# A change to a kernel

A Trainium2 kernel in raw Bass. Each change is traced through the code before it is run; then its result is given, and at the end why.

## The inputs

From the reference program:

~~~python
D_MODEL = 1024
BATCH = 1
SEQ = 512
DEPTH = 4
N_MIXERS = 3
EXPAND = 2
D_INNER = EXPAND * D_MODEL
POOL_WINDOWS = (2, 4, 8, 16)
N_POOL_GROUPS = len(POOL_WINDOWS)
POOL_GROUP = D_INNER // N_POOL_GROUPS
CONV_WIDTH = 3
N_HEADS = 16
QK_NOPE_DIM = 128
QK_ROPE_DIM = 64
V_HEAD_DIM = D_INNER // N_HEADS
Q_LORA_RANK = 384
KV_LORA_RANK = 256
MLA_IN_DIM = Q_LORA_RANK + KV_LORA_RANK + QK_ROPE_DIM + D_INNER
ATTN_SCALE = (QK_NOPE_DIM + QK_ROPE_DIM) ** -0.5
ROPE_BASE = 10000.0
Q_BLOCK = 128
NORM_EPS = 1e-6
MAX_POS_OFFSET = 1024
N_POOL = (DEPTH + 2) // 3
N_CONV = (DEPTH + 1) // 3
N_MLA = DEPTH // 3
DEPTH_2 = 1
HEAD_DIM = 64
SWA_HEADS = 4
SWA_KV_HEADS = 2
SWA_WINDOW = 128
SWA_BLOCK = 128
MOBA_HEADS = 4
MOBA_BLOCK = 256
MOBA_TOPK = 3
MOBA_QCHUNK = 64
DN_HEADS = 4
DN_HEAD_DIM = 128
DN_CONV = 4
DN_CHUNK = 64
D_FF = 2816
FFN_CONV = 3
NEG_INF = -1e30
SWA_Q = SWA_HEADS * HEAD_DIM
SWA_KV = SWA_KV_HEADS * HEAD_DIM
MOBA_W = MOBA_HEADS * HEAD_DIM
def setup_inputs(seed=0):
    out = dict(first_inputs(seed))
    for name, value in second_inputs(seed + 1).items():
        if name != "x":
            out[name + "_2"] = value
    return out
def setup_inputs(seed=0):
    import zlib
    import numpy as np
    out = dict(_drawn_inputs(seed))
    spreads = {}
    factors = {'mla_norm': 8.0,
     'mla_q_norm': 8.0,
     'mla_kv_norm': 8.0,
     'swa_sinks_2': 64.0,
     'ffn_conv_b_2': 3.436}
    for name, (base, spread) in spreads.items():
        noise = np.random.default_rng([zlib.crc32(name.encode()), seed]).standard_normal(out[name].shape)
        drawn = base * np.exp(spread * noise) if base else spread * noise
        out[name] = __import__('jax').numpy.asarray(drawn.astype(out[name].dtype))
    for name, factor in factors.items():
        out[name] = (out[name] * factor).astype(out[name].dtype)
    return out
~~~

## The kernel

This version passes the check below. Parts that the changes do not touch are left out, as marked.

~~~python
import concourse.bass as bass
import concourse.mybir as mybir
from contextlib import ExitStack
F32 = mybir.dt.float32
F32R = mybir.dt.float32r
I32 = mybir.dt.int32
ALU = mybir.AluOpType
ACT = mybir.ActivationFunctionType
AX = mybir.AxisListType
P = 128
S = 512
D = 1024
DI = 2048
DT = D // P
# ... lines 15 to 20 left out
SCALE = (128 + 64) ** -0.5
# ... lines 22 to 24 left out
TOGETHER = 3
GROUPED = ("pool0", "mixer", "ffn")
FIRST_HIS = (2, 2, 2, 2, 1, 1, 1, 1)
LEVELS = 6
CHUNK = 64
# ... lines 30 to 32 left out
RING = 4
BANKS = 4
# ... lines 35 to 45 left out
CONSTS = {}
# ... lines 47 to 49 left out
    CONSTS[_name] = _at
    _at += _n
NCONSTS = _at
# ... lines 53 to 60 left out
    tiles, units, held = [], 0, 0
# ... lines 62 to 69 left out
        for blk in range(4 if p == 0 else 2 if p < HEAD_PAIRS - 1 else 0):
# ... lines 71 to 75 left out
class Count:
    def __init__(self, start=0):
        self.n, self.i, self.per = start, None, 0
    def up(self, by=1):
        self.n += by
        return self.now()
    def now(self, ahead=0):
        return self.n + ahead if self.i is None else self.i * self.per + (self.n + ahead)
    def enter(self, i, per):
        self.i, self.per, self.first = i, per, self.n
    def leave(self, times):
        assert self.n == self.first + self.per, (self.n, self.first, self.per)
        self.n, self.i = self.first + self.per * times, None
# ... lines 89 to 92 left out
        self.made = 0
# ... lines 94 to 100 left out
OUT_ORDER = (0, 1, 2, 4, 5, 6, 7, 3)
# ... lines 102 to 110 stand in the diff
    pe = each("ssk") + each("ssq") + ["rowt"] + each("bb") + each("bg") + each("vt") + each("kt") + each("g1") + each("g2")
    pe += each("x1") + each("bg2")
# ... lines 113 to 116 left out
    act += each("edt") + each("vb") + each("kd") + each("xc") + each("egl", "eg")
    for l in range(1, LEVELS):
# ... lines 119 to 173 stand in the diff
        self.times, self.pers, self.loop = times, pers, eng.Fori(0, times)
    def __enter__(self):
        i = self.loop.__enter__()
        for c, per in self.pers.items():
# ... lines 178 to 187 left out
    per = {"pool0": 2 * IT + 2 * IT + IT + 4 * DT, "conv": 8 * IT + 4 * DT, "mla": 2 * 22 + UP_UNITS + 4 * DT,
           "final": 0, "mixer": 2 * 27 + 2 * DT, "ffn": 2 * 2 * FT + 6 * DT}
    per["pool1"] = per["pool0"]
    return sum(per[p] for p in phases) + RING
def program(nc, x_in, stream, params_in, consts_in, consts2_in, pos_in, out, phases):
    ctx = ExitStack()
    with ctx:
        def sb(name, shape, dt=F32, on=ctx):
            return on.enter_context(nc.sbuf_tensor(name, shape, dt))
        def sem(name):
            return ctx.enter_context(nc.semaphore(name))
        params = sb("params_sb", [P, NPARAMS])
        consts = sb("consts_sb", [P, NCONSTS])
        ones = sb("ones", [P, P])
        small = sb("small", [P, 16])
        gain_both = sb("gain_both", [P, DT])
        warm = sb("warm", [P, 1])
# ... lines 205 to 211 left out
        v_tok = sb("v_tok", [P, 4, 3, P], F32, late)
        late.close()
        late = ExitStack()
        probs = sb("probs", [P, 3, 2, S], F32, late)
        osq = sb("osq", [P, 2, 4, P], F32, late)
        probs_t = sb("probs_t", [P, 2, 2, S], F32, late)
# ... lines 218 to 226 left out
        w_hi = sb("w_hi", [P, RING, S], F32R)
        w_lo = sb("w_lo", [P, RING, S], F32R)
# ... lines 229 to 231 left out
        rstd = sb("rstd", [P, S])
        std = sb("std", [P, S])
# ... lines 234 to 238 left out
        r_final = prod
# ... lines 240 to 283 left out
        mixed = sb("mixed", [P, DT, S], F32, over)
        kb, decay = mixed[:, 0:4, :], mixed[:, 4:8, :]
        zc = sb("zc", [P, 4, S], F32, over)
        qf = sb("qf", [P, 4, S], F32, over)
# ... lines 288 to 290 left out
        a_kv = sb("a_kv", [P, 2, S], F32, over)
        b_v = sb("b_v", [P, 2, S], F32, over)
# ... lines 293 to 295 left out
        vf = sb("vf", [P, 4, S], F32, over)
        b_q = sb("b_q", [P, 2, S], F32, over)
        b_k = sb("b_k", [P, 2, S], F32, over)
        xt = sb("xt", [P, 4, 4, CHUNK], F32, over)
# ... lines 300 to 303 left out
        vbeta = sb("vbeta", [P, 4, 4, P], F32, over)
        kdec = sb("kdec", [P, 4, 4, P], F32, over)
        state = sb("state", [P, 4, P], F32, over)
        vnew = sb("vnew", [P, S], F32, over)
        consts2 = sb("consts2_sb", [P, NCONSTS2], F32, over)
        cpad = sb("cpad", [P, 4 + S], F32, over)
        cols = sb("cols", [P, 4, 68], F32, over)
        rc = sb("rc", [P, 16], F32, over)
# ... lines 312 to 314 left out
        absy, rn = std, raw
        bias_a = cy.rearrange("p a (h k) -> p (a h) k", k=2 * P)
        egl = sb("egl", [P, 4, 8], F32, over)
        soft = sb("soft", [P, 2, 3, 2], F32, over)
# ... lines 319 to 321 left out
        proj = ctx.enter_context(nc.psum_tensor("proj", [P, BANKS, S], F32))
        aux = ctx.enter_context(nc.psum_tensor("aux", [P, 4, S], F32))
# ... lines 324 to 328 left out
        stage_free = sem("stage_free")
        hi_done = sem("hi_done")
        slot_free = sem("slot_free")
        taken = sem("taken")
# ... lines 333 to 335 left out
        ssum_done = sem("ssum_done")
# ... lines 337 to 342 stand in the diff
        silu_done = sem("silu_done")
# ... lines 344 to 357 left out
        turned = sem("turned")
# ... lines 359 to 373 left out
        pair_scaled = sem("pair_scaled")
        gated = sem("gated")
        x_scaled = sem("x_scaled")
        mix_pe, mix_dve, mix_act = sem("mix_pe"), sem("mix_dve"), sem("mix_act")
        PE_STEP, DVE_STEP, ACT_STEP = (Steps(names) for names in mixer_steps())
        def banks(i):
            return proj[:, i, :] if i < BANKS else aux[:, i - BANKS, :]
        def blocks_of(ap):
            return ap.rearrange("p (b k) -> p b k", k=P)
        def level(l):
            return consts2[:, l * CHUNK:l * CHUNK + CHUNK].unsqueeze(1).broadcast_to([P, 4, CHUNK])
        def head_bank(h, i):
            return (aux if i == 0 else proj)[:, h, :]
        def compact(ap):
            return ap[:, 0:4 * CHUNK].rearrange("p (b k) -> p b k", k=CHUNK)
# ... lines 389 to 392 left out
        def within_of(h):
            return compact(kf[:, h, :])
        def pair_of(k):
            tl, qb = k // 4, k % 4
# ... lines 397 to 403 stand in the diff
            w = pair_of(k)[3]
            return bias_a[:, head, 2 * P - w:] if k < 8 else bias_b[:, head, 4 * P - w:]
        block = ctx.enter_context(nc.Block())
        def par(name, f):
            at = f + PARAMS[name]
            return params[:, bass.ds(at, 1)]
        def con(name, n=1, at=0):
            return consts[:, CONSTS[name] + at:CONSTS[name] + at + n]
# ... lines 412 to 436 left out
        MAXIMUM, BIAS, SUM, INVERSE = range(4)
# ... lines 438 to 466 left out
        def _(pool):
# ... lines 468 to 486 left out
            for p in range(HEAD_PAIRS):
# ... lines 488 to 496 left out
                for i in range(n[2]):
                    lo(0, n[0] + n[1] + i, first)
# ... lines 499 to 512 stand in the diff
                                       zc[:, :, blk * P:blk * P + P], ALU.mult).then_inc(gated, 1)
            lo_units(n, units - n)
        @block.tensor
        def _(pe):
# ... lines 517 to 545 left out
            def of_mixed(k):
                return act_h[:, OUT_ORDER[k], :], act_l[:, OUT_ORDER[k], :]
# ... lines 548 to 651 left out
                def turn(p, qb):
                    for h in (1, 0):
                        pe.wait_ge(probs2_done if h else probs_done, 4 * p + qb + 1)
                        for kb in range(qb + 1):
                            keys = slice(kb * P, kb * P + P)
                            mm = pe.transpose(score_banks(qb, S)[:, h, keys], pr[:, qb % 2, h, keys], con("ident", P))
                    mm.then_inc(turned, 1)
                def values(p, qb):
                    pe.wait_ge(pt_done, 4 * p + qb + 1)
                    if qb == 0:
                        pe.wait_ge(v_taken, 4 * (p // 2) + 4)
                        if p:
                            pe.wait_ge(og_done, 2 * p)
                        else:
                            pe.wait_ge(taken, tile.now() + BANKS)
                    for h in range(2):
                        of_head = slice((2 * (p % 2) + h) * P, (2 * (p % 2) + h) * P + P)
                        for kb in range(qb + 1):
                            mm = pe.matmul(proj[:, h, qb * P:qb * P + P], v_heads[:, p // 2 % 2, kb, of_head],
                                           pt[:, qb % 2, h, kb * P:kb * P + P], start=(kb == 0), stop=(kb == qb))
                    mm.then_inc(pv_done, 1)
# ... lines 673 to 742 left out
            def made(ins, name):
                ins.then_inc(mix_pe, 1)
                PE_STEP.next(name)
# ... lines 746 to 820 left out
            def inverse():
# ... lines 822 to 827 left out
                for l in range(1, LEVELS):
                    for h in HEADS:
                        if l == 1:
                            pe.wait_ge(mix_act, ACT_STEP["xc", h])
                            pe.wait_ge(mix_dve, DVE_STEP["qd", h])
                        else:
                            pe.wait_ge(mix_dve, DVE_STEP[f"xt{l - 1}", h])
                        made(per_chunk(h, 1, chunk_of(e_mat, h), chunk_of(x_mat, h)), (f"y{l}", h))
                    for h in HEADS:
                        pe.wait_ge(mix_act, ACT_STEP[f"yc{l}", h])
                        mm = per_chunk(h, 0, chunk_of(y_mat, h), chunk_of(xt, h))
# ... lines 839 to 855 stand in the diff
                    part = slice(64 * t, 64 * t + 64)
                    q, keys = (a_q[part, tl, :], a_kv[part, 0, :]) if tl < 2 else (b_q[part, tl - 2, :], b_k[part, tl - 2, :])
                    mm = pe.matmul(pair_scores(k)[:, t, :], q[:, qb * P:qb * P + P], keys[:, first:first + w],
# ... lines 859 to 875 stand in the diff
                toks = slice(c * CHUNK, c * CHUNK + CHUNK)
                if c:
# ... lines 878 to 907 stand in the diff
                if k < 0:
                    return
                tl, qb, first, w = pair_of(k)
                pe.wait_ge(mix_act, max(ACT_STEP["pc", k], ACT_STEP["oc", outputs_read]))
                if k:
                    pe.wait_ge(mix_act, ACT_STEP["mc", k - 1])
# ... lines 914 to 920 stand in the diff
                made(mm, ("pv", k))
            def output_sums(n, last_value):
                pe.wait_ge(mix_act, ACT_STEP["osq", n])
                if last_value >= 0:
# ... lines 925 to 980 stand in the diff
                    first_wait(k)
                    hi, lo = tiles_of(k)
                    for t in range(TOGETHER):
                        b = k * TOGETHER + t
                        if b % 4 == 0:
                            pe.wait_ge(stage_free, unit.now(1 + RING))
# ... lines 987 to 997 left out
            for n, ph in enumerate(phases):
# ... lines 999 to 1012 left out
                if ph == "mla":
                    latent_attention()
                    al.up(IT)
# ... lines 1016 to 1025 stand in the diff
                    project_out(FT, 6, al.n)
                    al.up(FT)
# ... lines 1028 to 1031 left out
                    two_sums[0] = two_norms(n)
# ... lines 1033 to 1038 stand in the diff
                    u = unit.n
                    pair = (u // 2) % 2
# ... lines 1041 to 1043 left out
                    act.wait_ge(loaded[pair], value)
                    act.wait_ge(slot_free, unit.now(1))
# ... lines 1046 to 1058 left out
            def operand_hi(f, gain, twice=False):
                act.activation(xh[:, f, :], x[:, f, :], ACT.Identity,
                               scale=gain_both[:, bass.ds(f, 1)] if twice else par(gain, f)).then_inc(xh_done, 1)
                hs.up()
# ... lines 1063 to 1079 stand in the diff
                        his(per_tile)
                        act.wait_ge(taken, tile.up() + BANKS)
# ... lines 1082 to 1195 left out
            def hybrid_mixer():
                act.dma_start(consts2[:, :], consts2_in).then_inc(consts2_loaded, 16)
                ins, convs = Count(), Count()
                def made(i, name):
                    i.then_inc(mix_act, 1)
                    act.wait_ge(mix_act, ACT_STEP.next(name))
# ... lines 1202 to 1280 left out
                for l in range(1, LEVELS):
# ... lines 1282 to 1284 left out
                    if l == 1:
                        act.wait_ge(consts2_loaded, 16)
                        act.wait_ge(mix_dve, DVE_STEP["e1", 3])
                    for i in range(2 * l - 2, 2 * l) if l <= BIASES // 2 else ():
# ... lines 1289 to 1291 left out
                            to, dist, slope = bias_b[:, i - 4, :], consts2[:, CONSTS2["dist"]:CONSTS2["dist"] + 4 * P], SLOPES_MOBA[i - 4]
# ... lines 1293 to 1305 stand in the diff
                    if k >= 2:
                        act.wait_ge(pair_scaled, k - 1)
                    for t in range(2):
                        e = act.activation(probs[:, k % 3, t, 0:w], pair_scores(k)[:, t, :], ACT.Exp, scale=-1.0,
                                           bias=soft[:, k % 2, 0, t:t + 1], accum_out=soft[:, k % 2, 1, t:t + 1])
                    if tl < 2:
                        for t in range(2):
                            sink = PARAMS["sinks"] + 2 * tl + t
                            e = act.activation(soft[:, k % 2, 2, t:t + 1], params[:, sink:sink + 1], ACT.Exp,
# ... lines 1315 to 1359 stand in the diff
                valued(PAIRS - 2)
                valued(PAIRS - 1)
                for k in range(4, DT):
                    act.wait_ge(mix_dve, DVE_STEP["on", k - 4])
# ... lines 1364 to 1442 left out
        def _(dve):
            unit, tile, step = Count(), Count(), Count()
            sqs, hs, stds, prods, als, silus, gates, xs = (Count() for _ in range(8))
            def link(ins):
                ins.then_inc(dve_step, 1)
                dve.wait_ge(dve_step, step.up())
# ... lines 1449 to 1469 left out
            def deviation(twice=False):
                if twice:
                    dve.scalar_tensor_tensor(ssum_gain[:, :], ssum[:, :], EPS, ssum_gain[:, :],
# ... lines 1473 to 1479 stand in the diff
                    return
                stds.up()
# ... lines 1482 to 1488 stand in the diff
                    link(dve.tensor_tensor(gain_both[:, :], params[:, PARAMS["final_norm"]:PARAMS["final_norm"] + DT],
# ... lines 1490 to 1663 left out
            def hybrid_mixer():
# ... lines 1665 to 1683 left out
                def made(ins, name):
                    ins.then_inc(mix_dve, 1)
                    dve.wait_ge(mix_dve, DVE_STEP.next(name))
# ... lines 1687 to 1725 left out
                made(dve.tensor_copy(cols[:, :, :], head_bank(0, 0)[:, 0:4 * 68].rearrange("p (b k) -> p b k", k=68)), "cols")
# ... lines 1727 to 1767 left out
                    made(dve.tensor_tensor(within_of(h), compact(head_bank(h, 0)), decay_of(h), ALU.mult), ("at", h))
# ... lines 1769 to 1774 left out
                for l in range(1, LEVELS):
# ... lines 1776 to 1779 left out
                    for h in HEADS:
                        dve.wait_ge(mix_pe, PE_STEP[f"p{l}", h])
                        if l < LEVELS - 1:
                            link(dve.tensor_tensor(x_mat[:, h, :, :], x_mat[:, h, :, :], compact(head_bank(h, 1)),
                                                   ALU.subtract))
# ... lines 1785 to 1791 stand in the diff
                    if k < 8:
                        link(dve.tensor_tensor(sums, sums, soft[:, k % 2, 2, :], ALU.add))
                    made(dve.reciprocal(sums, sums), ("rs", k))
                def maxima(k):
                    tl, w = k // 4, pair_of(k)[3]
                    dve.wait_ge(mix_pe, PE_STEP["s", k])
                    for t, head in enumerate(pair_heads(tl)):
                        scores = pair_scores(k)[:, t, :]
                        ins = dve.tensor_tensor_reduce(scores, scores, bias_of(k, head), -1.0,
                                                       less_sinks[:, 2 * tl + t:2 * tl + t + 1] if tl < 2 else 3e38,
                                                       ALU.add, ALU.min, soft[:, k % 2, 0, t:t + 1])
                    made(ins, ("mx", k))
                def lo_of_mixed(k):
                    als.up()
                    dve.wait_ge(ah_done, als.now())
                    dve.tensor_tensor(act_l[:, k, :], mixed[:, k, :], act_h[:, k, :].bitcast(F32),
                                      ALU.subtract).then_inc(al_done, 1)
                def scaled_x(f):
# ... lines 1810 to 1848 stand in the diff
                lo_of_mixed(7)
                lo_of_mixed(3)
            dve.memset(ssum[:, :], 0.0).then_inc(taken, BANKS)
            dve.memset(std[:, :], 0.0).then_inc(slot_free, RING)
            dve.wait_ge(taken, BANKS)
            dve.wait_ge(slot_free, RING)
# ... lines 1855 to 1948 left out
    def tile(w, cols, pad=None):
# ... lines 1950 to 2043 left out
    def put(name, v, at=0):
# ... lines 2045 to 2057 left out
    consts = np.zeros((P, NCONSTS), np.float32)
# ... lines 2059 to 2073 left out
    pc, cc = p % CHUNK, np.arange(CHUNK)[None, :]
# ... lines 2075 to 2102 left out
~~~

## The check

Each version is built for the chip and then run in the instruction-level simulator with its race detector on. The run must end, and the outputs must be finite and agree with the reference within bounds. A version can fail by a data race, a semaphore race, a deadlock, NaN or inf, wrong values, a read of memory that it has not written, or a refusal by the build. The simulator fills memory that was never written with NaN and refuses most reads of bytes that still belong to an earlier tile.

## Change 1, to the kernel above

~~~diff
--- before.py
+++ after.py
@@ -102,9 +102,9 @@
 BIASES = 8
 HEADS = range(4)
 CHUNKS = S // CHUNK
-PAIRS = 16
-SLOTS = ((0, 1), (2, 3), (4, 5), (6, 7), (8, 9), (10, 11), (12,), (13,))
-AFTER_STEPS = (14, 15)
+PAIRS = 2 * CHUNKS
+EARLY_OUT = 3
+SPARE_BANK = 0
 def mixer_steps():
     def each(*names):
         return [(n, h) for h in HEADS for n in names]
@@ -119,55 +119,40 @@
         pe += each(f"y{l}") + each(f"p{l}")
         dve += (each(f"e{l + 1}") if l < LEVELS - 1 else []) + each(f"xt{l}")
         act += each(f"yc{l}") + ([("fill", 2 * l - 2), ("fill", 2 * l - 1)] if l <= BIASES // 2 else [])
-    pe += each("wt")
-    act += each("nw")
-    for blk in range(4):
-        pe += [("av", blk)]
-        act += [("avc", blk)]
-    dve += ["rf"]
-    def scaled(k):
-        dve.append(("rs", k))
-    def maximum(k):
-        dve.append(("mx", k))
+    pe += [("s", 0)] + each("wt") + each("u") + [("s", 1), ("av", 0), ("av", 1), ("o", 0), ("su", 0), ("av", 2), ("av", 3)]
+    act += each("nw") + [("avc", 0), ("avc", 1), ("ex", 0), ("oc", 0), ("avc", 2), ("avc", 3), ("ex", 1)]
+    dve += [("mx", 0)] + each("uc") + [("mx", 1), ("st", 0), ("rs", 0)]
     def turned(k):
-        if k >= 0:
-            pe.append(("t", k))
-            act.append(("pc", k))
+        pe.append(("t", k))
+        act.append(("pc", k))
     def valued(k):
         if k >= 0:
             pe.append(("pv", k))
             act.append(("mc", k))
-    for c, slots in enumerate(SLOTS):
-        a, b = slots[0], slots[-1]
-        pe += [("s", a), ("nv", c)] + ([("s", b)] if b > a else [])
-        act += [("vn", c), ("ex", a)]
+    for c in range(1, CHUNKS):
+        a, b = 2 * c, 2 * c + 1
+        pe += [("s", a), ("nv", c), ("s", b)]
+        act += [("ex", a)]
         turned(a - 2)
         pe += [("o", c)] + ([("su", c)] if c < CHUNKS - 1 else [])
-        act += [("oc", c)] + ([("osq", c // 2)] if c % 2 else []) + ([("ex", b)] if b > a else [])
+        act += [("oc", c)] + ([("osq", c // 2)] if c % 2 else []) + [("ex", b)]
         valued(a - 3)
-        if b > a:
-            turned(b - 2)
-        if c % 2:
-            pe += [("osum", c // 2)]
-        if b > a:
-            valued(b - 3)
-        dve += ([("rs", a - 1)] if a else []) + [("mx", a)] + ([("rs", a), ("mx", b)] if b > a else [])
-        dve += [("st", c)] if c < CHUNKS - 1 else []
-    for k in AFTER_STEPS:
-        pe.append(("s", k))
-        act.append(("ex", k))
-        dve += [("rs", k - 1), ("mx", k)]
-        turned(k - 2)
-        valued(k - 3)
+        turned(b - 2)
+        if c % 2 == 0:
+            pe += [("osum", c // 2 - 1)]
+        valued(b - 3)
+        dve += [("rs", a - 1), ("vn", c), ("mx", a), ("mx", b)] + ([("st", c)] if c < CHUNKS - 1 else []) + [("rs", a)]
+    pe += [("osum", CHUNKS // 2 - 1)]
     act += ["osqrt"]
-    dve += [("rs", PAIRS - 1), "orc", "orn"] + each("on")
     turned(PAIRS - 2)
     valued(PAIRS - 3)
+    turned(PAIRS - 1)
     pe += ["ornt"]
-    turned(PAIRS - 1)
     valued(PAIRS - 2)
-    pe += each("ob")
+    pe += [("ob", 0), ("ob", 1)]
     valued(PAIRS - 1)
+    pe += [("ob", 2), ("ob", 3)]
+    dve += [("rs", PAIRS - 1), "scaled", "orc", "orn"] + each("on")
     return pe, dve, act
 class Rolled:
     def __init__(self, eng, times, pers):
@@ -337,6 +322,7 @@
         stat_done = sem("stat_done")
         both_done = sem("both_done")
         std_done = sem("std_done")
+        log_done = sem("log_done")
         prod_done = sem("prod_done")
         ah_done = sem("ah_done")
         al_done = sem("al_done")
@@ -397,7 +383,11 @@
             first = max(qb - 1, 0) if tl < 2 else 0
             return tl, qb, first * P, (qb + 1 - first) * P
         def pair_scores(k):
-            return aux[:, 2 * (k % 2):2 * (k % 2) + 2, 0:pair_of(k)[3]]
+            return proj[:, 2 * (k % 2):2 * (k % 2) + 2, 0:pair_of(k)[3]]
+        def norm_bank(h):
+            return proj[:, SPARE_BANK, :] if h == 1 else aux[:, h, :]
+        def update_bank(h):
+            return proj[:, 2 + h, :] if h < 2 else aux[:, h - 2, :]
         def pair_heads(tl):
             return (tl, tl + 2) if tl < 2 else (2 * tl - 4, 2 * tl - 3)
         def bias_of(k, head):
@@ -499,14 +489,14 @@
                 first += sum(n)
             n = n_units(phases[:phases.index("mixer") + 1]) - RING - 2 * DT + RING
             lo_units(first, n - first)
-            for k in range(PAIRS):
+            for k in range(PAIRS - 1):
                 w = pair_of(k)[3]
                 pool.wait_ge(mix_dve, DVE_STEP["rs", k])
                 for t in range(2):
                     ins = pool.tensor_scalar(probs[:, k % 3, t, 0:w], probs[:, k % 3, t, 0:w], soft[:, k % 2, 1, t:t + 1],
                                              None, ALU.mult)
                 ins.then_inc(pair_scaled, 1)
-                if k % 4 == 3 and k < 15 or k == 13:
+                if k % 4 == 3 or k == PAIRS - 2:
                     blk = min(k // 4, 3)
                     pool.wait_ge(mix_act, ACT_STEP["osq", blk])
                     pool.tensor_tensor(mixed[:, 4:8, blk * P:blk * P + P], mixed[:, 4:8, blk * P:blk * P + P],
@@ -839,17 +829,32 @@
                         if l < LEVELS - 1:
                             mm = per_chunk(h, 1, chunk_of(xt, h), chunk_of(y_mat, h))
                         made(mm, (f"p{l}", h))
-                for h in HEADS:
-                    pe.wait_ge(mix_dve, DVE_STEP[f"xt{LEVELS - 1}", h])
+                attend(0)
+                for first in (0, 2):
+                    for h in (first, first + 1):
+                        pe.wait_ge(mix_dve, DVE_STEP[f"xt{LEVELS - 1}", h])
                     for blk in range(4):
-                        for i in range(2):
-                            r = CHUNK * i
-                            mm = pe.matmul(compact(head_bank(h, i))[:, blk, :], blocks_of(vf[:, h, :])[r:r + CHUNK, blk, :],
-                                           xt[r:r + CHUNK, h, blk, :], start=True, stop=True)
-                    made(mm, ("wt", h))
+                        for r in (0, CHUNK):
+                            for h, rows_at in ((first, r), (first + 1, CHUNK - r)):
+                                col = blk * P + rows_at
+                                mm = pe.matmul(head_bank(h, 0)[:, col:col + CHUNK],
+                                               blocks_of(vf[:, h, :])[rows_at:rows_at + CHUNK, blk, :],
+                                               xt[rows_at:rows_at + CHUNK, h, blk, :], start=True, stop=True)
+                                if blk == 3 and r:
+                                    made(mm, ("wt", h))
+                for h in HEADS:
+                    if h >= 2:
+                        pe.wait_ge(mix_act, ACT_STEP["nw", h - 2])
+                    for blk in range(4):
+                        for r in (0, CHUNK):
+                            mm = pe.matmul(update_bank(h)[r:r + CHUNK, blk * P:blk * P + P], xt[r:r + CHUNK, h, blk, :],
+                                           vbeta[r:r + CHUNK, h, blk, :], start=True, stop=True)
+                    made(mm, ("u", h))
             def attend(k):
                 _, qb, first, w = pair_of(k)
                 tl = k // 4
+                if k == 1:
+                    pe.wait_ge(mix_dve, DVE_STEP["uc", 1])
                 if k >= 2:
                     pe.wait_ge(mix_act, ACT_STEP["ex", k - 2])
                 for t in range(2):
@@ -859,17 +864,12 @@
                                    start=True, stop=True)
                 made(mm, ("s", k))
             def new_values(c):
-                blk, r = c // 2, CHUNK * (c % 2)
+                r = CHUNK * (c % 2)
                 toks = slice(c * CHUNK, c * CHUNK + CHUNK)
-                if c:
-                    pe.wait_ge(mix_dve, DVE_STEP["st", c - 1])
-                for h in HEADS:
-                    o = banks(0)[r:r + CHUNK, h * P:h * P + P]
-                    mm = pe.matmul(o, xt[r:r + CHUNK, h, blk, :], vbeta[r:r + CHUNK, h, blk, :], start=(h == 0), stop=(c == 0),
-                                   skip_group_check=True)
-                    if c:
-                        mm = pe.matmul(o, vf[:, h, toks], state[:, h, :], start=False, stop=True,
-                                       skip_group_check=True)
+                pe.wait_ge(mix_dve, DVE_STEP["st", c - 1])
+                for h in HEADS:
+                    mm = pe.matmul(aux[r:r + CHUNK, 0, h * P:h * P + P], vf[:, h, toks], state[:, h, :],
+                                   start=(h == 0), stop=True, skip_group_check=True)
                 made(mm, ("nv", c))
             def output_and_update(c, last_value):
                 blk, r = c // 2, CHUNK * (c % 2)
@@ -878,30 +878,40 @@
                     pe.wait_ge(mix_act, ACT_STEP["oc", c - 1] if last_value < 0 else
                                max(ACT_STEP["oc", c - 1], ACT_STEP["mc", last_value]))
                     for h in HEADS:
-                        pe.matmul(banks(1)[:, h * CHUNK:h * CHUNK + CHUNK], state[:, h, :], qf[:, h, toks],
+                        pe.matmul(aux[:, 1, h * CHUNK:h * CHUNK + CHUNK], state[:, h, :], qf[:, h, toks],
                                   start=(h == 0), stop=False, skip_group_check=True)
-                pe.wait_ge(mix_act, ACT_STEP["vn", c])
-                for h in HEADS:
-                    mm = pe.matmul(banks(1)[:, h * CHUNK:h * CHUNK + CHUNK], vnew[r:r + CHUNK, h * P:h * P + P],
-                                   within_of(h)[r:r + CHUNK, blk, :],
+                    pe.wait_ge(mix_dve, DVE_STEP["vn", c])
+                else:
+                    pe.wait_ge(mix_dve, DVE_STEP["uc", 3])
+                def values_of(h):
+                    return vnew[r:r + CHUNK, h * P:h * P + P] if c else vbeta[0:CHUNK, h, 0, :]
+                for h in HEADS:
+                    mm = pe.matmul(aux[:, 1, h * CHUNK:h * CHUNK + CHUNK], values_of(h), within_of(h)[r:r + CHUNK, blk, :],
                                    start=(c == 0 and h == 0), stop=True, skip_group_check=True)
                 made(mm, ("o", c))
                 if c < CHUNKS - 1:
                     for h in HEADS:
-                        mm = pe.matmul(banks(0)[:, h * P:h * P + P], kdec[r:r + CHUNK, h, blk, :],
-                                       vnew[r:r + CHUNK, h * P:h * P + P], start=(h == 0), stop=True,
-                                       skip_group_check=True)
+                        mm = pe.matmul(aux[:, 0, h * P:h * P + P], kdec[r:r + CHUNK, h, blk, :], values_of(h),
+                                       start=(h == 0), stop=True, skip_group_check=True)
                     made(mm, ("su", c))
+            def turn_values_in(blk):
+                if blk < 2:
+                    pe.wait_ge(mix_act, ACT_STEP["nw", 2 + blk])
+                else:
+                    pe.wait_ge(mix_act, ACT_STEP["avc", blk - 2])
+                for i, v in enumerate((a_kv[:, 1, :], b_v[:, 0, :], b_v[:, 1, :])):
+                    mm = pe.transpose(aux[:, 2 + blk % 2, i * P:i * P + P], v[:, blk * P:blk * P + P], con("ident", P))
+                made(mm, ("av", blk))
             def turn(k):
-                if k < 0:
-                    return
                 w = pair_of(k)[3]
-                if k:
-                    pe.wait_ge(mix_act, ACT_STEP["pc", k - 1])
-                pe.wait_ge(pair_scaled, k + 1)
+                pe.wait_ge(mix_act, ACT_STEP["pc", k - 1] if k else ACT_STEP["avc", 3])
+                if k < PAIRS - 1:
+                    pe.wait_ge(pair_scaled, k + 1)
+                else:
+                    pe.wait_ge(mix_dve, DVE_STEP["scaled"])
                 for t in range(2):
                     for kb_ in range(w // P):
-                        mm = pe.transpose(banks(2 + t)[:, kb_ * P:kb_ * P + P],
+                        mm = pe.transpose(aux[:, 2 + t, kb_ * P:kb_ * P + P],
                                           probs[:, k % 3, t, kb_ * P:kb_ * P + P], con("ident", P))
                 made(mm, ("t", k))
             def values(k, outputs_read):
@@ -914,7 +924,7 @@
                 for kb_ in range(w // P):
                     for t, head in enumerate(pair_heads(tl)):
                         at = 64 * t if tl < 2 else P + 64 * head
-                        mm = pe.matmul(banks(1)[64 * t:64 * t + 64, 2 * P:3 * P],
+                        mm = pe.matmul(aux[64 * t:64 * t + 64, 1, 2 * P:3 * P],
                                        v_tok[:, first // P + kb_, at // P, at % P:at % P + 64],
                                        probs_t[:, k % 2, t, kb_ * P:kb_ * P + P],
                                        start=(kb_ == 0), stop=(kb_ == w // P - 1), skip_group_check=True)
@@ -925,56 +935,76 @@
                     pe.wait_ge(mix_act, ACT_STEP["mc", last_value])
                 for h in HEADS:
                     col = 3 * P + 4 * n + h
-                    mm = pe.matmul(banks(1)[:, col:col + 1], osq[:, n % 2, h, :], ones[:, 0:1],
+                    mm = pe.matmul(aux[:, 1, col:col + 1], osq[:, n % 2, h, :], ones[:, 0:1],
                                    start=True, stop=True, skip_group_check=True)
                 made(mm, ("osum", n))
             def hybrid_mixer():
                 project_in(14)
                 delta_products()
                 inverse()
-                pe.wait_ge(mix_act, ACT_STEP["nw", 3])
-                for blk in range(4):
-                    if blk >= 2:
-                        pe.wait_ge(mix_act, ACT_STEP["avc", blk - 2])
-                    for i, v in enumerate((a_kv[:, 1, :], b_v[:, 0, :], b_v[:, 1, :])):
-                        mm = pe.transpose(banks(2 + blk % 2)[:, i * P:i * P + P], v[:, blk * P:blk * P + P], con("ident", P))
-                    made(mm, ("av", blk))
-                for c, slots in enumerate(SLOTS):
-                    a, b = slots[0], slots[-1]
+                attend(1)
+                turn_values_in(0)
+                turn_values_in(1)
+                output_and_update(0, -1)
+                turn_values_in(2)
+                turn_values_in(3)
+                for c in range(1, CHUNKS):
+                    a, b = 2 * c, 2 * c + 1
                     attend(a)
                     new_values(c)
-                    if b > a:
-                        attend(b)
-                    if a == 2:
-                        pe.wait_ge(mix_act, ACT_STEP["avc", 3])
+                    attend(b)
                     turn(a - 2)
                     output_and_update(c, a - 4)
                     values(a - 3, c)
-                    if b > a:
-                        turn(b - 2)
-                    if c % 2:
-                        output_sums(c // 2, a - 3)
-                    if b > a:
-                        values(b - 3, c)
-                for k in AFTER_STEPS:
-                    attend(k)
-                    turn(k - 2)
-                    values(k - 3, CHUNKS - 1)
+                    turn(b - 2)
+                    if c % 2 == 0:
+                        output_sums(c // 2 - 1, a - 3)
+                    values(b - 3, c)
+                output_sums(CHUNKS // 2 - 1, PAIRS - 4)
+                pe.wait_ge(mix_act, ACT_STEP["ex", PAIRS - 1])
+                assert (tile.n + TOGETHER) % BANKS == SPARE_BANK
+                pe.wait_ge(taken, tile.now(TOGETHER))
+                out_products(0)
                 turn(PAIRS - 2)
-                pe.wait_ge(mix_act, ACT_STEP["osqrt"])
+                out_products(1)
                 values(PAIRS - 3, CHUNKS - 1)
+                turn(PAIRS - 1)
                 pe.wait_ge(mix_dve, DVE_STEP["orc"])
                 for blk in range(4):
-                    mm = pe.transpose(banks(0)[0:4, blk * P:blk * P + P], rc[:, blk * 4:blk * 4 + 4], con("ident", P))
+                    mm = pe.transpose(aux[0:4, 0, blk * P:blk * P + P], rc[:, blk * 4:blk * 4 + 4], con("ident", P))
                 made(mm, "ornt")
-                turn(PAIRS - 1)
+                out_products(2)
                 values(PAIRS - 2, CHUNKS - 1)
                 pe.wait_ge(mix_dve, DVE_STEP["orn"])
-                for h in HEADS:
-                    made(pe.matmul(banks(4 + h), consts[0:4, CONSTS["ident"] + h:CONSTS["ident"] + h + 1]
-                                   .broadcast_to([4, P]), rn[0:4, :], start=True, stop=True), ("ob", h))
+                norm_rows(0)
+                norm_rows(1)
                 values(PAIRS - 1, CHUNKS - 1)
-                pe.wait_ge(mix_act, ACT_STEP["mc", PAIRS - 1])
+                norm_rows(2)
+                norm_rows(3)
+                for k in range(EARLY_OUT, DT):
+                    out_products(k)
+                tile.up(TOGETHER)
+                pe.wait_ge(mix_dve, DVE_STEP["on", 1])
+                for t in range(DT - TOGETHER):
+                    products(tile.n % BANKS, DT, of_mixed)
+                al.up(DT)
+            def norm_rows(h):
+                made(pe.matmul(norm_bank(h), consts[0:4, CONSTS["ident"] + h:CONSTS["ident"] + h + 1]
+                               .broadcast_to([4, P]), rn[0:4, :], start=True, stop=True), ("ob", h))
+            def out_products(k):
+                pe.wait_ge(al_done, al.n + k + 1)
+                hi, lo = of_mixed(k)
+                for t in range(TOGETHER):
+                    b = k * TOGETHER + t
+                    if b % 4 == 0:
+                        pe.wait_ge(stage_free, unit.now(1 + RING))
+                    o, slot, cols = proj[:, (tile.n + t) % BANKS, :], unit.n % RING, slice(b % 4 * P, b % 4 * P + P)
+                    pe.matmul(o, w_hi[:, slot, cols], hi, start=(k == 0), stop=False)
+                    pe.matmul(o, w_hi[:, slot, cols], lo, start=False, stop=False)
+                    mm = pe.matmul(o, w_lo[:, slot, cols], hi, start=False, stop=(k == DT - 1))
+                    if b % 4 == 3:
+                        mm.then_inc(slot_free, 1)
+                        unit.up()
             def together(tiles_of, first_wait, ks):
                 pe.wait_ge(taken, tile.now(TOGETHER))
                 for k in range(ks):
@@ -1016,10 +1046,6 @@
                 if ph == "mixer":
                     hybrid_mixer()
                     two_sums[0] = False
-                    together(of_mixed, lambda k: pe.wait_ge(al_done, al.n + k + 1), DT)
-                    for t in range(DT - TOGETHER):
-                        products(tile.n % BANKS, DT, of_mixed)
-                    al.up(DT)
                     stats()
                 if ph == "ffn":
                     project_in(2 * FT)
@@ -1033,6 +1059,7 @@
         @block.scalar
         def _(act):
             unit, tile = Count(), Count()
+            logs = Count()
             sqs, hs, stds, als, prods, silus, gates, xs = (Count() for _ in range(8))
             def his(n):
                 for _ in range(n):
@@ -1063,17 +1090,24 @@
             def deviation(ahead, twice=False):
                 if ahead:
                     his(4)
+                act.activation(warm[:, :], ones[:, 0:1], ACT.Ln)
                 if twice:
                     stds.up()
                     act.wait_ge(stat_done, stds.n)
-                    act.activation(std[:, :], aux[:, 1, :], ACT.Sqrt, bias=con("eps2"), scale=1.0 / D).then_inc(std_done, 1)
+                    act.activation(std[:, :], aux[:, 1, :], ACT.Ln, bias=con("eps2"), scale=1.0 / D).then_inc(log_done, 1)
+                    act.wait_ge(log_done, logs.up())
+                    act.activation(rstd[:, :], std[:, :], ACT.Exp, scale=-0.5).then_inc(std_done, 1)
                     stds.up()
                     act.wait_ge(stat_done, stds.n)
-                    act.activation(r_final[:, :], aux[:, 0, :], ACT.Sqrt, bias=con("eps"), scale=1.0 / D).then_inc(std_done, 1)
+                    act.activation(r_final[:, :], aux[:, 0, :], ACT.Ln, bias=con("eps"), scale=1.0 / D).then_inc(log_done, 1)
+                    act.wait_ge(log_done, logs.up())
+                    act.activation(r_final[:, :], r_final[:, :], ACT.Exp, scale=-0.5).then_inc(std_done, 1)
                     return
                 stds.up()
                 act.wait_ge(stat_done, stds.n)
-                act.activation(std[:, :], aux[:, 0, :], ACT.Sqrt, bias=con("eps"), scale=1.0 / D).then_inc(std_done, 1)
+                act.activation(std[:, :], aux[:, 0, :], ACT.Ln, bias=con("eps"), scale=1.0 / D).then_inc(log_done, 1)
+                act.wait_ge(log_done, logs.up())
+                act.activation(rstd[:, :], std[:, :], ACT.Exp, scale=-0.5).then_inc(std_done, 1)
             def out_tiles(per_tile, gain, ahead, twice):
                 with Rolled(act, DT // 4, {unit: 4 * per_tile, tile: 4, sqs: 8 if twice else 4, hs: 4 if gain else 0}) as i:
                     for t in range(4):
@@ -1293,13 +1327,10 @@
                         made(act.activation(to, dist, ACT.Copy, scale=-slope), ("fill", i))
                 for h in HEADS:
                     act.wait_ge(mix_pe, PE_STEP["wt", h])
-                    for i in range(2):
-                        ins = act.activation(vf[:, h, :].rearrange("p (b r k) -> p b r k", r=2, k=CHUNK)[:, :, i, :],
-                                             compact(head_bank(h, i)), ACT.Copy, scale=-1.0)
-                    made(ins, ("nw", h))
-                for blk in range(4):
+                    made(act.activation(vf[:, h, :], head_bank(h, 0), ACT.Copy, scale=-1.0), ("nw", h))
+                def values_in(blk):
                     act.wait_ge(mix_pe, PE_STEP["av", blk])
-                    made(act.activation(v_tok[:, blk, :, :], blocks_of(banks(2 + blk % 2)[:, 0:3 * P]), ACT.Copy), ("avc", blk))
+                    made(act.activation(v_tok[:, blk, :, :], blocks_of(aux[:, 2 + blk % 2, 0:3 * P]), ACT.Copy), ("avc", blk))
                 def exponentials(k):
                     tl, w = k // 4, pair_of(k)[3]
                     act.wait_ge(mix_dve, DVE_STEP["mx", k])
@@ -1315,45 +1346,44 @@
                                                bias=soft[:, k % 2, 0, t:t + 1])
                     made(e, ("ex", k))
                 def turned(k):
-                    if k >= 0:
-                        w = pair_of(k)[3]
-                        act.wait_ge(mix_pe, PE_STEP["t", k])
-                        made(act.activation(probs_t[:, k % 2, :, 0:w], proj[:, 2:4, 0:w], ACT.Copy), ("pc", k))
+                    w = pair_of(k)[3]
+                    act.wait_ge(mix_pe, PE_STEP["t", k])
+                    made(act.activation(probs_t[:, k % 2, :, 0:w], aux[:, 2:4, 0:w], ACT.Copy), ("pc", k))
+                def outputs_in(c):
+                    act.wait_ge(mix_pe, PE_STEP["o", c])
+                    made(act.activation(mixed[:, 4:8, c * CHUNK:c * CHUNK + CHUNK],
+                                        aux[:, 1, 0:4 * CHUNK].rearrange("p (h k) -> p h k", k=CHUNK), ACT.Copy), ("oc", c))
                 def valued(k):
                     if k < 0:
                         return
                     tl, qb = k // 4, k % 4
                     act.wait_ge(mix_pe, PE_STEP["pv", k])
-                    made(act.activation(mixed[:, tl, qb * P:qb * P + P], banks(1)[:, 2 * P:3 * P], ACT.Copy), ("mc", k))
+                    made(act.activation(mixed[:, tl, qb * P:qb * P + P], aux[:, 1, 2 * P:3 * P], ACT.Copy), ("mc", k))
                     if qb == 3 and tl < 3:
                         hi_of_mixed(tl)
                 def hi_of_mixed(k):
                     act.activation(act_h[:, k, :], mixed[:, k, :], ACT.Copy).then_inc(ah_done, 1)
-                for c, slots in enumerate(SLOTS):
-                    a, b = slots[0], slots[-1]
-                    r = CHUNK * (c % 2)
-                    act.wait_ge(mix_pe, PE_STEP["nv", c])
-                    made(act.activation(vnew[r:r + CHUNK, :], banks(0)[r:r + CHUNK, :], ACT.Copy), ("vn", c))
+                values_in(0)
+                values_in(1)
+                exponentials(0)
+                outputs_in(0)
+                values_in(2)
+                values_in(3)
+                exponentials(1)
+                for c in range(1, CHUNKS):
+                    a, b = 2 * c, 2 * c + 1
                     exponentials(a)
                     turned(a - 2)
-                    act.wait_ge(mix_pe, PE_STEP["o", c])
-                    made(act.activation(mixed[:, 4:8, c * CHUNK:c * CHUNK + CHUNK],
-                                        banks(1)[:, 0:4 * CHUNK].rearrange("p (h k) -> p h k", k=CHUNK), ACT.Copy), ("oc", c))
+                    outputs_in(c)
                     if c % 2:
                         toks = slice(c // 2 * P, c // 2 * P + P)
                         made(act.activation(osq[:, c // 2 % 2, :, :], mixed[:, 4:8, toks], ACT.Square), ("osq", c // 2))
-                    if b > a:
-                        exponentials(b)
+                    exponentials(b)
                     valued(a - 3)
-                    if b > a:
-                        turned(b - 2)
-                        valued(b - 3)
-                for k in AFTER_STEPS:
-                    exponentials(k)
-                    turned(k - 2)
-                    valued(k - 3)
+                    turned(b - 2)
+                    valued(b - 3)
                 act.wait_ge(mix_pe, PE_STEP["osum", 3])
-                made(act.activation(rc[:, :], banks(1)[:, 3 * P:3 * P + 16], ACT.Sqrt, bias=con("eps"), scale=1.0 / P), "osqrt")
+                made(act.activation(rc[:, :], aux[:, 1, 3 * P:3 * P + 16], ACT.Sqrt, bias=con("eps"), scale=1.0 / P), "osqrt")
                 turned(PAIRS - 2)
                 valued(PAIRS - 3)
                 turned(PAIRS - 1)
@@ -1473,7 +1503,6 @@
                                              ALU.mult, ALU.add).then_inc(both_done, 1)
                     stds.up()
                     dve.wait_ge(std_done, stds.n)
-                    link(dve.reciprocal(rstd[:, :], std[:, :]))
                     stds.up()
                     dve.wait_ge(stat_done, stds.n)
                     link(dve.memset(ssum[:, :], 0.0))
@@ -1482,7 +1511,6 @@
                 dve.wait_ge(stat_done, stds.n)
                 link(dve.memset(ssum[:, :], 0.0))
                 dve.wait_ge(std_done, stds.n)
-                link(dve.reciprocal(rstd[:, :], std[:, :]))
             def out_tiles(per_tile, gain, twice):
                 if twice:
                     link(dve.memset(ssum_gain[:, :], 0.0))
@@ -1785,7 +1813,6 @@
                         made(dve.tensor_tensor(xt[:, h, :, :], xt[:, h, :, :], compact(head_bank(h, 0)),
                                                ALU.subtract), (f"xt{l}", h))
                 dve.wait_ge(std_done, stds.n)
-                made(dve.reciprocal(r_final[:, :], r_final[:, :]), "rf")
                 def scale_of(k):
                     sums = soft[:, k % 2, 1, :]
                     dve.wait_ge(mix_act, ACT_STEP["ex", k])
@@ -1810,39 +1837,52 @@
                     dve.scalar_tensor_tensor(x[:, f, :], x[:, f, :], par("final_norm", f), r_final[:, :],
                                              ALU.mult, ALU.mult).then_inc(x_scaled, 1)
                 dve.wait_ge(mix_act, ACT_STEP["fill", BIASES - 1])
-                for c, slots in enumerate(SLOTS):
-                    a, b = slots[0], slots[-1]
-                    if a:
-                        scale_of(a - 1)
+                def update_state(c):
+                    dve.wait_ge(mix_pe, PE_STEP["su", c])
+                    for h in HEADS:
+                        if c:
+                            ins = dve.scalar_tensor_tensor(state[:, h, :], state[:, h, :], egl[:, h, c:c + 1],
+                                                           aux[:, 0, h * P:h * P + P], ALU.mult, ALU.add)
+                        else:
+                            ins = dve.tensor_copy(state[:, h, :], aux[:, 0, h * P:h * P + P])
+                    made(ins, ("st", c))
+                maxima(0)
+                for h in HEADS:
+                    dve.wait_ge(mix_pe, PE_STEP["u", h])
+                    made(dve.tensor_copy(vbeta[:, h, :, :], blocks_of(update_bank(h))), ("uc", h))
+                maxima(1)
+                update_state(0)
+                scale_of(0)
+                scaled_x(0)
+                for c in range(1, CHUNKS):
+                    a, b = 2 * c, 2 * c + 1
+                    r = CHUNK * (c % 2)
+                    scale_of(a - 1)
+                    dve.wait_ge(mix_pe, PE_STEP["nv", c])
+                    made(dve.tensor_tensor(blocks_of(vnew[r:r + CHUNK, :]), blocks_of(aux[r:r + CHUNK, 0, :]),
+                                           vbeta[r:r + CHUNK, :, c // 2, :], ALU.add), ("vn", c))
                     maxima(a)
-                    if b > a:
-                        scale_of(a)
-                        maxima(b)
+                    maxima(b)
+                    if c < CHUNKS - 1:
+                        update_state(c)
+                    scale_of(a)
                     scaled_x(c)
-                    if c < CHUNKS - 1:
-                        dve.wait_ge(mix_pe, PE_STEP["su", c])
-                        for h in HEADS:
-                            if c:
-                                ins = dve.scalar_tensor_tensor(state[:, h, :], state[:, h, :], egl[:, h, c:c + 1],
-                                                               banks(0)[:, h * P:h * P + P], ALU.mult, ALU.add)
-                            else:
-                                ins = dve.tensor_copy(state[:, h, :], banks(0)[:, h * P:h * P + P])
-                        made(ins, ("st", c))
                     if c in (4, 6):
                         lo_of_mixed((c - 4) // 2)
-                for k in AFTER_STEPS:
-                    scale_of(k - 1)
-                    maxima(k)
                 scale_of(PAIRS - 1)
+                for t in range(2):
+                    ins = dve.tensor_scalar(probs[:, (PAIRS - 1) % 3, t, :], probs[:, (PAIRS - 1) % 3, t, :],
+                                            soft[:, (PAIRS - 1) % 2, 1, t:t + 1], None, ALU.mult)
+                made(ins, "scaled")
                 lo_of_mixed(2)
                 dve.wait_ge(mix_act, ACT_STEP["osqrt"])
                 made(dve.reciprocal(rc[:, :], rc[:, :]), "orc")
                 dve.wait_ge(mix_pe, PE_STEP["ornt"])
-                made(dve.tensor_copy(rn[0:4, :], banks(0)[0:4, :]), "orn")
+                made(dve.tensor_copy(rn[0:4, :], aux[0:4, 0, :]), "orn")
                 dve.wait_ge(gated, 4)
                 for h in HEADS:
                     dve.wait_ge(mix_pe, PE_STEP["ob", h])
-                    made(dve.scalar_tensor_tensor(mixed[:, 4 + h, :], mixed[:, 4 + h, :], par("dn_norm", 0), banks(4 + h),
+                    made(dve.scalar_tensor_tensor(mixed[:, 4 + h, :], mixed[:, 4 + h, :], par("dn_norm", 0), norm_bank(h),
                                                   ALU.mult, ALU.mult), ("on", h))
                     if h:
                         lo_of_mixed(3 + h)
~~~

### Trace

1. The hunks, in order.
- Constants and `mixer_steps`: `SLOTS`/`AFTER_STEPS` go; the pe, dve and act step orders change, with new steps `u`, `uc`, `scaled` and with `vn` moved to DVE.
- New semaphore `log_done`.
- `pair_scores` moves from aux to proj; `norm_bank` and `update_bank` are added.
- Pool: the scaling loop stops at k=14, and gating of block 3 moves to k=14.
- PE: `wt` becomes interleaved, `u` precomputes T·vbeta, `new_values` is only vf·state into aux 0, outputs use aux 1, the transposes of `turn` and `turn_values_in` use aux 2/3, and `out_products` is split into the tail. Waits on `osqrt` and `mc 15` are removed.
- ACT: `deviation` uses Ln then Exp; the mixer order changes.
- DVE: the reciprocals of rstd and r_final go; `uc`, `vn` and pair 15's scaling are added.

2. Do the step lists match the engine programs? PE: s0, wt0-3, u0-3, s1, av0, av1, o0, su0, av2, av3, and for c=1: s2, nv1, s3, t0, o1, su1, t1, pv0. `inverse`, `hybrid_mixer` and the loop issue exactly that. At c=2: s4, nv2, s5, t2, o2, su2, pv1, t3, osum0, pv2. At c=7 there is no su and no osum; then osum3, t14, pv13, t15, ornt, pv14, ob0, ob1, pv15, ob2, ob3. DVE at c=1: rs1, vn1, mx2, mx3, st1, rs2, as coded. ACT at c=1: ex2, pc0, oc1, osq0, ex3, pc1, mc0, as coded; its tail is osqrt, pc14, mc13, pc15, mc14, mc15. All match.

3. `wt`: is one bank written by two row tiles at once? For first=0 the order is (h0, rows 0, aux 0), (h1, rows 64, aux 1), (h0, rows 64, aux 0), (h1, rows 0, aux 1). The third shares rows with the second, and the Trainium skill's TensorE page says matmuls start and complete in program order, so the first has ended when the second has. The column blk*128+rows_at matches vf's (b r k) layout, so `nw` copies straight across.

4. `u` and `uc`. `update_bank` gives proj 2, proj 3, aux 0, aux 1. The last readers of proj 2/3 were the `yc5` copies, which PE waited for; aux 0/1 wait for `nw` 0/1. `uc` overwrites vbeta[h] only after u h. `attend(1)` writes proj 2/3 after `DVE_STEP["uc", 1]`, and o0/su0 write aux 1/0 after `uc` 3. The `attend(0)` banks proj 0/1 were also freed by `yc5`. Closed.

5. Recurrence. nv c waits st c-1; its h=0 start clears aux 0's bits for the 64 partitions it writes, so the other heads overwrite. vn c adds vbeta[r:r+64,:,c//2,:], shape [64,4,128] on each side, with both inputs at partition r. su c follows the vn c wait. The values equal the old u + (-w)S. At c=0, `values_of` reads vbeta rows 0..63 of block 0, which is u itself.

6. Scores and soft. attend(k) waits ex k-2, the last reader of its banks. ex a writes probs[a%3], last read by t(a-3), and ACT has passed pc(a-3). ex b follows pc(a-2)=pc(b-3). The soft sums are guarded by `pair_scaled` k-1; at k=15 that is 14 of Pool's 15 increments. Pair 15 has w=512, so DVE's full-row scaling is right, and turn(15) waits `scaled`.

7. Is there a wait cycle? At c: s b needs ex a-1 from the previous trip; vn c needs nv c; mx b needs s b; su c needs vn c; rs a needs ex a, which needs only mx a and rs a-2. In the tail, lo(2) needs hi(2) after mc11, orc needs osqrt, and ornt needs orc. `out_products(0..2)` touch units 0 to 2, within the four RING units Pool converts ahead. No cycle is visible.

8. Ln/Exp: rsqrt(v)=exp(-0.5 ln v) holds, and `log_done` orders the pair. DVE still waits `std_done` before using the result. The warm writes of successive `deviation` calls are separated by the `log_done` waits. Who fills `ones`, and its order with ACT's first read, stands in left-out lines.

9. Tail banks. The assertion needs tile.n % 4 = 1; the total stands in left-out lines. out_products then use proj 1..3, after `ACT_STEP["ex", PAIRS - 1]`. norm banks: aux 0 after orn, proj 0 after ex14, aux 2/3 after values(15) waited pc15. The later products in proj 0 wait `on` 1. Closed.

10. Bank aux 1 holds outputs (columns 0..255), pair values (256..383) and norm sums (384..399). Within the loop, o c waits oc c-1 and mc a-4; values(a-3) waits oc c and mc a-4; osum waits mc a-3. Each of these three has a wait that crosses columns, so the ordering is kept by bank.

11. Is the tail of aux 1 kept likewise? osum 3 is made, then ACT runs `act.activation(rc[:, :], aux[:, 1, 3 * P:3 * P + 16], ACT.Sqrt`. PE's next write of aux 1 is values(13), into columns 256..383. The old code placed `pe.wait_ge(mix_act, ACT_STEP["osqrt"])` directly before it; the diff removes that line. The waits left in values(13) are max(pc13, oc7) and mc12, and ACT's order is ... pc13, mc12, osqrt: the highest value waited for is one below osqrt.

12. Does anything between order them? Before it come ex15 (earlier than osqrt), `taken`, al_done for tiles 0 and 1 (DVE after mc7), stage_free for units within the ring converted ahead, and turn(14) with pc13 and pair_scaled 15 (rs14). None follows osqrt. The first PE wait that implies it is `DVE_STEP["orc"]`, after values(13) and turn(15).

13. So ACT's read and PE's write of aux 1, in all four quadrants, are unordered. The Trainium skill's PSUM page says two engines on one bank and quadrant collide even at disjoint columns, and tells authors to guard by bank. `out_products(0)`, `turn(14)` and `out_products(1)` only put time between them; time is not an order. The bytes differ, so whether the detector objects depends on its testing banks; the check's own list counts a PSUM bank conflict as a race.

14. Elsewhere: the removed `mc 15` wait is covered by the last al_done, since tile 3's lo part needs its hi after mc15. The removed `avc 3` wait lives on in turn(0).

15. Weighing: sequence, values and slots hold as far as printed. The one fault is the dropped `osqrt` wait, leaving the Sqrt read of aux 1 unordered with values(13)'s matmuls. The forecast is a PSUM bank race there; the remaining chance of passing lies in the disjoint columns of the two accesses.

Verdict before the run: it fails with a data race (chance of passing: 30 in 100).

### Result

The version failed with a data race.

~~~text
PsumBankConflict: PSUM bank conflict (core 0): PE WRITE(aux) and the earlier PE WRITE(aux) both use PSUM bank 4, partitions 0-31, and nothing orders them: the earlier instruction is PE instruction #7648 and engine PE is only synchronized with PE instructions through #7629. PSUM collision: two Tensor Engine matmuls from different row tiles (stationary operands at SBUF partitions 0 and 64, tiling mode 64x128) write the same PSUM bank quadrant (partitions 0-127 and 0-127) without ordering. The PE array runs different row tiles of one tiling mode concurrently; on trn2 this is NRT error 1004 (PSUM_COLLISION) at 4 or more fp32 columns per matmul and silently wrong sums at 1-2 columns.
Prior Instruction I-5885 :  PE Matmult wait:S[mix_dve]>=79 out=[dt.float32@aux_set:[[2048, 128], [1, 64]]] in=[dt.float32@xt_set:[[1024, 64], [1, 64]], dt.float32@vf_set:[[2048, 64], [1, 128]]] start_tensor_calc=True stop_tensor_calc=True tile_size=(64, 128) tile_position=(0, 0) 
Current Instruction I-5887 :  PE Matmult out=[dt.float32@aux_set+64:[[2048, 128], [1, 64]]] in=[dt.float32@xt_set+65536:[[1024, 64], [1, 64]], dt.float32@vf_set+131072:[[2048, 64], [1, 128]]] start_tensor_calc=True stop_tensor_calc=True tile_size=(64, 128) tile_position=(64, 0) 
~~~

## Trying a fix

The message names two `wt` matmuls into PSUM bank 4, `aux` bank 0: I-5885 from row tile 0 at column 0, I-5887 from row tile 64 at column 64, PE synchronized only through #7629. In the new loop, h=0 sends `rows_at` 0 and then 64 to `head_bank(0, 0)`, with no wait between. Queue order does not separate row tiles; the old code gave the second row tile `proj`. A repair needs one bank per row tile. `attend(0)` now holds `proj` 0 and 1, so each head pair splits its two `aux` banks by row tile. Both `nw` copies then read both banks: they must wait for the pair's last `wt`, and `u` and `av` for its last `nw`. Step 11's missing `osqrt` wait, also a bank conflict, is restored.

~~~diff
--- before.py
+++ after.py
@@ -837,6 +837,6 @@
                         for r in (0, CHUNK):
                             for h, rows_at in ((first, r), (first + 1, CHUNK - r)):
-                                col = blk * P + rows_at
-                                mm = pe.matmul(head_bank(h, 0)[:, col:col + CHUNK],
+                                col = (h - first) * 4 * CHUNK + blk * CHUNK
+                                mm = pe.matmul(head_bank(first + rows_at // CHUNK, 0)[:, col:col + CHUNK],
                                                blocks_of(vf[:, h, :])[rows_at:rows_at + CHUNK, blk, :],
                                                xt[rows_at:rows_at + CHUNK, h, blk, :], start=True, stop=True)
@@ -845,5 +845,5 @@
                 for h in HEADS:
                     if h >= 2:
-                        pe.wait_ge(mix_act, ACT_STEP["nw", h - 2])
+                        pe.wait_ge(mix_act, ACT_STEP["nw", 1])
                     for blk in range(4):
                         for r in (0, CHUNK):
@@ -897,5 +897,5 @@
             def turn_values_in(blk):
                 if blk < 2:
-                    pe.wait_ge(mix_act, ACT_STEP["nw", 2 + blk])
+                    pe.wait_ge(mix_act, ACT_STEP["nw", 3])
                 else:
                     pe.wait_ge(mix_act, ACT_STEP["avc", blk - 2])
@@ -968,4 +968,5 @@
                 turn(PAIRS - 2)
                 out_products(1)
+                pe.wait_ge(mix_act, ACT_STEP["osqrt"])
                 values(PAIRS - 3, CHUNKS - 1)
                 turn(PAIRS - 1)
@@ -1327,6 +1328,10 @@
                         made(act.activation(to, dist, ACT.Copy, scale=-slope), ("fill", i))
                 for h in HEADS:
-                    act.wait_ge(mix_pe, PE_STEP["wt", h])
-                    made(act.activation(vf[:, h, :], head_bank(h, 0), ACT.Copy, scale=-1.0), ("nw", h))
+                    first, at = h // 2 * 2, h % 2 * 4 * CHUNK
+                    act.wait_ge(mix_pe, PE_STEP["wt", first + 1])
+                    for i in range(2):
+                        ins = act.activation(vf[:, h, :].rearrange("p (b r k) -> p b r k", r=2, k=CHUNK)[:, :, i, :],
+                                             compact(aux[:, first + i, at:at + 4 * CHUNK]), ACT.Copy, scale=-1.0)
+                    made(ins, ("nw", h))
                 def values_in(blk):
                     act.wait_ge(mix_pe, PE_STEP["av", blk])
~~~

Each `aux` bank now takes one row tile, and two heads of four 64-column chunks fill exactly 512 columns. Step counts stay the same, and every widened wait names a step whose producers were already issued, so no wait cycle is expected. The halved `nw` copy uses the old access pattern. The restored wait orders the Sqrt read before `values(13)`. The remaining risk is a later fault hidden so far, in the reordered tail or in left-out lines; a pass is more likely than not. Chance of passing: 77 in 100.

The patched version passed the check.

The run confirms that the patched version passes the simulator's check; it was not run on a chip. The patch cures the fault: each `aux` bank takes one row tile, and the widened waits fit banks shared by two heads. It gives up the single `nw` copy, the `u` 2 start after `nw` 0 alone and the `av` 0 start before `nw` 3. The `osqrt` wait was not tested alone. The try's "A repair needs one bank per row tile" is too strict: a wait on the completion of one row tile's matmuls before the other row tile writes the bank would order them too.

## Why change 1 failed

The rule that decides the case stands on the Trainium skill's PSUM page: matmuls from different row tiles must not write one bank and quadrant at the same time, and software has to keep them apart. Before the change, half `i` went to `head_bank(h, i)`, so the halves had separate banks. The fault is real on a chip: that page measured error 1004 at four or more fp32 columns.

The trace in hindsight. The forecast named a data race, but not the one that was reported. Step 3 met the deciding lines and closed them. Its "the first has ended when the second has" gives only completion order; nothing makes the third matmul start after the first ends.

Step 15's "The one fault" is also false: there are at least two. The `osqrt` suspicion of steps 11 to 13 follows from the printed waits, and the patched version lacks that fault, since it restores `pe.wait_ge(mix_act, ACT_STEP["osqrt"])` before `values(PAIRS - 3, CHUNKS - 1)`. No run had that fault alone. Steps 8 and 9 rested partly on left-out lines.

Step 12's "The first PE wait that implies it" names the wrong wait: `turn(15)` already waits `ACT_STEP["pc", 14]`, which follows `osqrt` in ACT's order, though it too comes after `values(13)`. Step 13's appeal to "the check's own list" is unsupported: the printed check names data races but no bank conflict.

To carry over. When a change puts matmuls from different row tiles of one tiling mode, such as those here with stationary operands at partitions 0 and 64, into one PSUM bank and quadrant, look for a wait on completion or an explicit drain that orders them, or give each row tile its own bank; in-order completion on TensorE does not keep the two row tiles apart.
